# A change to a kernel

A Trainium2 kernel in raw Bass. Each change is traced through the code before it is run; then its result is given, and at the end why.

## The inputs

From the reference program:

~~~python
D_MODEL = 2048
BATCH = 1
SEQ = 256
DEPTH = 1
SGU_WIDTH = D_MODEL // 2
SGU_CHUNK = 128
SGU_GROUPS = 8
SGU_GROUP_DIM = SGU_WIDTH // SGU_GROUPS
HY_WIDTH = D_MODEL // 2
HY_ORDER = 2
HY_SHORT = 3
HY_EMB = 33
HY_BANDS = (HY_EMB - 1) // 2
HY_FILTER_HIDDEN = 64
HY_DIRS = 2
HY_DECAY_TARGET = 1e-2
HY_FAST_DECAY = 0.3
HY_SLOW_DECAY = 1.5
HY_FILTER_INIT_SCALE = 0.05
N_BRANCHES = 2
D_FF = 4 * D_MODEL
IN_WIDTH = 2 * SGU_WIDTH + (HY_ORDER + 1) * HY_WIDTH + N_BRANCHES * D_MODEL
N_MOD = 6
DEEPNORM_ALPHA = (2.0 * DEPTH) ** 0.25
DEEPNORM_BETA = (8.0 * DEPTH) ** -0.25
LN_EPS = 1e-5
DEPTH_2 = 2
PLE_DIM = 256
POOL_EXPAND = 2
E_POOL = POOL_EXPAND * D_MODEL
POOL_WINDOWS = (2, 4, 8, 16)
N_POOL_GROUPS = len(POOL_WINDOWS)
G_POOL = E_POOL // N_POOL_GROUPS
N_HEADS = D_MODEL // 128
Q_RANK = 512
KV_RANK = 512
NOPE_DIM = 128
ROPE_DIM = 64
V_DIM = 128
QK_DIM = NOPE_DIM + ROPE_DIM
E_MLA = N_HEADS * V_DIM
ROPE_THETA = 10000.0
Q_BLOCK = 128
NEG_INF = -1e30
def setup_inputs(seed=0):
    out = dict(first_inputs(seed))
    for name, value in second_inputs(seed + 1).items():
        if name != "x":
            out[name + "_2"] = value
    return out
def setup_inputs(seed=0):
    import zlib
    import numpy as np
    out = dict(_drawn_inputs(seed))
    spreads = {}
    factors = {'b_ada': 4.589,
     'b_in': 8.0,
     'sgu_ln_g': 8.0,
     'sgu_ln_b': 8.0,
     'sgu_b': 8.0,
     'hy_conv_b': 8.0,
     'hy_w1': 5.372,
     'hy_b1': 8.0,
     'hy_w2': 4.528,
     'hy_b2': 8.0,
     'hy_freq': 8.0,
     'hy_w3': 4.513,
     'b_o': 4.278,
     'b_m1': 8.0,
     'b_m2': 3.976,
     'post_norm_2': 2.74,
     'pool_scale_2': 3.306,
     'mla_q_norm_2': 5.577,
     'mla_kv_norm_2': 3.804,
     'ple_norm_2': 23.172}
    for name, (base, spread) in spreads.items():
        noise = np.random.default_rng([zlib.crc32(name.encode()), seed]).standard_normal(out[name].shape)
        drawn = base * np.exp(spread * noise) if base else spread * noise
        out[name] = __import__('jax').numpy.asarray(drawn.astype(out[name].dtype))
    for name, factor in factors.items():
        out[name] = (out[name] * factor).astype(out[name].dtype)
    return out
~~~

## The kernel

This version passes the check below. Parts that the changes do not touch are left out, as marked.

~~~python
from contextlib import ExitStack
import math
import numpy as np
import concourse.bass as bass
from concourse import mybir
from concourse.alu_op_type import AluOpType as ALU
F32 = mybir.dt.float32
F32R = mybir.dt.float32r
I32 = mybir.dt.int32
ACT = mybir.ActivationFunctionType
AX = mybir.AxisListType
ds = bass.ds
P = 128
S = 256
D = 2048
KT = D // P
# ... lines 17 to 121 left out
        self.first, self.rounds, self.chunks = first, rounds, chunks
        self.pattern = "".join(f + r for f, r in chunks)
# ... lines 124 to 153 left out
def stages():
# ... lines 155 to 157 left out
    first = 0
    for name, rounds, chunks in STREAM:
# ... lines 160 to 174 left out
def block_kernel(nc, a, out):
    ctx = ExitStack()
    ST = stages()
    def sem(name):
        return ctx.enter_context(nc.semaphore(name))
# ... lines 180 to 185 left out
    res = at("res", 64, [2, D])
    x_hi = at("x_hi", 80, [KT, S], F32R)
    xT = at("xT", 80, [KT, S])
    x_lo = at("x_lo", 96, [KT, S], F32R)
# ... lines 190 to 277 left out
    y_fm = [at(f"y_fm{i}", 190 + 4 * i, [4, S]) for i in range(2)]
    bias_bc = [at(f"bias_bc{i}", kb, [CH]) for i, kb in enumerate((198, 200, 168, 170))]
    ident = at("ident", 202, [P])
# ... lines 281 to 283 left out
    mod = at("mod", 203.5, [6, KT])
# ... lines 285 to 310 left out
    ps = ctx.enter_context(nc.psum_tensor("ps", [P, 8, CH], F32))
    fm_ps = [ps[:, 4 + 2 * g:6 + 2 * g, :].rearrange("p a (b s) -> p (a b) s", s=S) for g in range(2)]
# ... lines 313 to 323 left out
    mod_ready = sem("mod_ready")
    pair_empty = sem("pair_empty")
    fm_full = sem("fm_full")
    fm_empty = sem("fm_empty")
# ... lines 328 to 359 left out
    s_step = sem("s_step")
# ... lines 361 to 385 left out
    gate_stored = [sem(f"gate_stored{i}") for i in range(2)]
    gate_loaded = [sem(f"gate_loaded{i}") for i in range(2)]
    mix_ready = sem("mix_ready")
    mix_turned = sem("mix_turned")
    x_again = sem("x_again")
    normed_ready = sem("normed_ready")
    bias_o_in = sem("bias_o_in")
    ln_in = [sem(f"ln_in{i}") for i in range(2)]
# ... lines 394 to 399 stand in the diff
    tile_full = sem("tile_full")
    tile_scaled = sem("tile_scaled")
    tile_hi = sem("tile_hi")
    tile_lo = sem("tile_lo")
    g2_ready = sem("g2_ready")
    ff_ready = sem("ff_ready")
    ln2_in = sem("ln2_in")
    res_ready = sem("res_ready")
# ... lines 408 to 415 left out
    direct_hi = sem("direct_hi")
# ... lines 417 to 448 left out
    DIRECT = dict(mixed=0, ln1=4, ln2=12, pooled=20, scaled=28, p=36, h=(37, 51), h2=41, q=45, kv=46, o=47)
# ... lines 450 to 453 left out
    def chunk_end(st, i, c):
        pattern = "".join(f + r for f, r in st.chunks[:c + 1])
# ... lines 456 to 497 left out
    def _(sync):
        def load(st, i, j, src):
            slot = st.slot(j)
            kind = st.pattern[j]
# ... lines 502 to 593 left out
        st = ST["in_vu"]
        for j, kind in enumerate(st.pattern):
# ... lines 596 to 612 left out
        st = ST["mix"]
        w = b = 0
        for j, kind in enumerate(st.pattern):
# ... lines 616 to 622 left out
        st = ST["w_o"]
        w = 0
        for j, kind in enumerate(st.pattern):
# ... lines 626 to 656 left out
        def chunks(st, w, col):
# ... lines 658 to 662 left out
        st = ST["pool_g"]
# ... lines 664 to 682 left out
        st = ST["mla_in"]
# ... lines 684 to 710 left out
    def _(pool):
        steps = [0]
        def then(ins):
            steps[0] += 1
            ins.then_inc(g_step, 1)
            pool.wait_ge(g_step, steps[0])
# ... lines 717 to 740 left out
        pool.wait_ge(fm_full, 2)
        load_spec(0)
        pool.wait_ge(mod_ready, 1)
# ... lines 744 to 746 left out
        pool.wait_ge(fm_full, 3)
# ... lines 748 to 750 left out
        for i in range(4):
            if i >= 2:
                pool.wait_ge(mix_ready, i - 1)
            if i < 2:
                pool.wait_ge(fm_full, 4)
# ... lines 756 to 769 left out
        pool.dma_start(res[:], a["x"][0].rearrange("(t p) n -> p t n", p=P)).then_inc(x_again, 16)
        pool.wait_ge(normed_ready, 2)
# ... lines 772 to 775 left out
        pool.wait_ge(fm_empty, 12)
        load_ln(0)
        pool.wait_ge(fm_full, 28)
# ... lines 779 to 782 left out
        pool.wait_ge(half_used, end(ST["m2"]))
        pool.dma_start(ln2_g[:], a["ln2_g"][0].partition_broadcast(P)).then_inc(ln2_in, 16)
        pool.dma_start(ln2_b[:], a["ln2_b"][0].partition_broadcast(P)).then_inc(ln2_in, 16)
        pool.wait_ge(normed_ready, 5)
        pool.dma_start(pool_r[:], a["k_pool"].partition_broadcast(P)).then_inc(pool_in, 16)
        pool.wait_ge(fm_full, 47)
# ... lines 789 to 794 left out
        for b in (0, 2):
            nc.gpsimd.affine_select(out=mask[:, b], in_=mask[:, b], compare_op=ALU.is_ge, fill=NEG, base=0,
                                    pattern=[[-1, P]], channel_multiplier=1).then_inc(mask_ready, 1)
# ... lines 798 to 800 left out
    def _(pe):
        mm = nc.tensor.matmul
        def products(st, i, j, half, kt, hi, lo, banks, first, last, tiles=(0, 1)):
            slot = st.half_slot(j, half)
            pe.wait_ge(lo_split, st.half(i, j) + half + 1)
            for c in range(2):
                wh, wl = (w[slot][:, c * CH:(c + 1) * CH] for w in (w_hi, w_lo))
                k = kt + c if isinstance(kt, int) else kt[0]
                start, stop = (first and c == 0, last and c == 1) if isinstance(kt, int) else (first, last)
                for t in tiles:
                    bank = banks(c, t)
                    xh, xl = (x(k)[:, t * P:(t + 1) * P] if callable(x) else x[:, k, t * P:(t + 1) * P]
                              for x in (hi, lo))
                    mm(bank, xh, wl, start=start, stop=False)
                    mm(bank, xh, wh, start=False, stop=False)
                    ins = mm(bank, xl, wh, start=False, stop=stop)
            if 1 in tiles:
                ins.then_inc(half_used, 1)
            elif last and half == 1:
                ins.then_inc(first_done, 1)
        def idle_turns(bank, n):
            for _ in range(n):
                nc.tensor.transpose(ps[:, bank, 0:P], ident[:], ident[:])
        def pair(m):
            return lambda c, t: ps[:, 2 * m + t, :]
        def chunk(st, i, c, m, m_static, hi, lo, kts=KT, middle=None, early=None):
# ... lines 827 to 840 left out
        def units(st, i, m, hi, lo, which, tiles=(0, 1), c=0, ready=None):
            base = sum(len(f + r) for f, r in st.chunks[:c])
            loads = [base + j for j, kind in enumerate("".join(st.chunks[c])) if kind == "w"]
# ... lines 844 to 850 left out
        def split_units(st, i, m, hi, lo, which, c=0, ready=None):
            units(st, i, m, hi, lo, which[:-2], c=c, ready=ready)
            for t in range(2):
                units(st, i, m, hi, lo, which[-2:], (t,), c=c, ready=ready)
        def turned_chunk(st, m, g, turn_q, hi, lo, ahead=False):
            for q in range(2):
                if q or not ahead:
                    turn_q(q)
            pe.wait_ge(pair_empty, m - 1)
            for u in range(4):
                pe.wait_ge(fm_empty, g + u - 3)
# ... lines 862 to 893 stand in the diff
            turn_tile_0(g)
            idle_turns(2 * (m % 2) + 1, 10)
            def tile_0(half):
                pe.wait_ge(tile_lo, half + 1)
                products(st, 0, loads[0], half, 2 * half, x_hi, x_lo, pair(m % 2), half == 0, False, (0,))
            def normed_turn(q):
                pe.wait_ge(normed_ready, n + q + 1)
                turn(g + q, res, q)
            def unit_half(u, half, tiles=(0, 1)):
                if half:
                    pe.wait_ge(fm_empty, g + u - 3)
                else:
                    pe.wait_ge(normed_half, n + u + 1)
                products(st, 0, loads[u], half, 4 * u + 2 * half, x_hi, x_lo, pair(m % 2), u + half == 0,
# ... lines 908 to 914 stand in the diff
            unit_half(0, 1, (1,))
            unit_half(1, 0)
            normed_turn(2)
            unit_half(1, 1)
            normed_turn(3)
            for u in (2, 3):
                unit_half(u, 0)
                unit_half(u, 1)
# ... lines 923 to 955 left out
        def turn(g, src, q, slot=None):
            slot = g % 2 if slot is None else slot
            if not isinstance(g, int) or g >= 6:
                pe.wait_ge(fm_empty, g - 5)
            for k in range(4):
                for t in range(2):
                    ins = nc.tensor.transpose(fm_ps[slot][:, k, t * P:(t + 1) * P],
                                              src[:, t, (4 * q + k) * P:(4 * q + k + 1) * P], ident[:])
            ins.then_inc(fm_full, 1)
        def turn_heads(g, q):
            pe.wait_ge(fm_empty, g - 5)
# ... lines 967 to 970 left out
            ins.then_inc(fm_full, 1)
# ... lines 972 to 1003 left out
        st = ST["first"]
        def group_half(q, c, half, first=None, last=None):
# ... lines 1006 to 1008 left out
        def group_unit(q, c, first=None, last=None):
# ... lines 1010 to 1067 left out
        st = ST["in_vu"]
# ... lines 1069 to 1071 left out
        st = ST["in_h"]
# ... lines 1073 to 1083 left out
        st = ST["in_h2"]
# ... lines 1085 to 1089 left out
        def turn_signal(n):
            b, o = n // 2, n % 2
            if n == 0:
                pe.wait_ge(fm_empty, 2)
# ... lines 1094 to 1102 left out
        def forward(n):
            pe.wait_ge(tm_lo, n + 1)
            if n == 0:
                pe.wait_ge(mod_ready, 1)
# ... lines 1107 to 1126 left out
        def turn_back(n):
# ... lines 1128 to 1132 left out
            ins.then_inc(fm_full if n % 2 else hy_i, 1)
        st = ST["in_g"]
# ... lines 1135 to 1144 left out
        st = ST["mix"]
        pe.wait_ge(fm_empty, 2)
        for i in range(4):
# ... lines 1148 to 1150 left out
            if i == 1:
                pe.wait_ge(ada_added, 16 * 2)
                pe.wait_ge(fm_empty, 4)
# ... lines 1154 to 1157 left out
            if i:
                pe.wait_ge(mod_ready, 2)
                pe.wait_ge(mix_ready, i)
                turn(8 + i - 1, mixed[(i - 1) % 2], 0)
        st = ST["w_o"]
        def mixed_turned(u):
            pe.wait_ge(fm_empty, 5 + u)
        pe.wait_ge(pair_empty, 25)
        units(st, 0, 26, x_hi, x_lo, range(2), ready=mixed_turned)
        pe.wait_ge(mix_ready, 4)
        turn(11, mixed[1], 0)
        units(st, 0, 26, x_hi, x_lo, range(2, 4), ready=mixed_turned)
        for c in (1, 2, 3):
            pe.wait_ge(pair_empty, 26 + c - 1)
# ... lines 1172 to 1189 stand in the diff
                        pe.wait_ge(pair_empty, n + 30)
                        turn(n + 15, ff_stage[1 - c], 0, slot=(1 + c) % 2)
            return body
        rounds(pe, st, m1_round(st, 0))
        rounds(pe, ST["m1b"], m1_round(ST["m1b"], 8))
        st = ST["m2"]
        def m2_chunk(c, which, many=units):
            many(st, c, 46 + c, x_hi, x_lo, which, ready=lambda u: pe.wait_ge(fm_lo, 7 + 16 * c + u))
# ... lines 1198 to 1203 left out
        pe.wait_ge(fm_empty, 28)
# ... lines 1205 to 1211 left out
        st = ST["pool_u"]
# ... lines 1213 to 1226 left out
        def pool_g_round(i):
            pe.wait_ge(fm_empty, i * 2 + 34)
# ... lines 1229 to 1243 left out
        st = ST["pool_out"]
# ... lines 1245 to 1249 left out
        pe.wait_ge(fm_empty, 47)
# ... lines 1251 to 1255 left out
        ins.then_inc(fm_full, 1)
        units(st, 0, 74, pooled_hi, pooled_lo, range(2, 7))
        pe.wait_ge(fm_empty, 48)
# ... lines 1259 to 1262 left out
        pe.wait_ge(fm_empty, 49)
# ... lines 1264 to 1271 left out
        st = ST["mla_in"]
        pe.wait_ge(pair_empty, 85)
        for u in range(4):
            pe.wait_ge(fm_empty, 54 + u)
# ... lines 1276 to 1282 left out
        st = ST["k_pe"]
        pe.wait_ge(pair_empty, 87)
        for half in range(2):
# ... lines 1286 to 1311 left out
        pe.wait_ge(fm_empty, 58)
# ... lines 1313 to 1376 left out
        pe.wait_ge(fm_empty, 59)
# ... lines 1378 to 1385 left out
        st = ST["mla_g"]
# ... lines 1387 to 1401 left out
        st = ST["w_out"]
        pe.wait_ge(pair_empty, 106)
        for u in range(4):
# ... lines 1405 to 1407 left out
            pe.wait_ge(fm_empty, 60 + u)
# ... lines 1409 to 1418 left out
    def _(act):
        steps = [0]
        def then(ins):
            steps[0] += 1
            ins.then_inc(s_step, 1)
            act.wait_ge(s_step, steps[0])
# ... lines 1425 to 1427 left out
        def round_half(st, i, j, half):
# ... lines 1429 to 1434 left out
            nc.scalar.copy(by_ktile(st, w_hi[st.half_slot(j, half)][:, 0:n]), raw_half(st, j, half)).then_inc(hi_split, 1)
# ... lines 1436 to 1445 left out
        def run(st, i, hook, before=None, tail=None):
# ... lines 1447 to 1460 left out
        def no(i, c):
            pass
        def direct(g, hi, scale=None, slot=None):
            act.wait_ge(fm_full, g - 3)
            bank = fm_ps[g % 2 if slot is None else slot]
            if scale is None:
                ins = nc.scalar.copy(hi, bank)
            else:
# ... lines 1469 to 1474 stand in the diff
                act.wait_ge(mod_ready, 4)
            for k in range(2):
                n = 4 * q + k
                ins = nc.scalar.activation(y_fm[q % 2][:, k, s], fm_ps[g % 2][:, k, s], ACT.Identity,
                                           scale=scale[:, n:n + 1], bias=bias[:, n:n + 1])
            then(ins)
            nc.scalar.copy(x_hi[:, 4 * q:4 * q + 2, s], y_fm[q % 2][:, 0:2, s]).then_inc(direct_hi, 1)
            act.wait_ge(y_ready, q + 1 if g < 16 else q + 5)
            nc.scalar.copy(x_hi[:, 4 * q + 2:4 * q + 4, s], y_fm[q % 2][:, 2:4, s]).then_inc(direct_hi, 1)
        def affine(scale, bias, q):
# ... lines 1485 to 1499 left out
        nc.scalar.activation(hid_dif[HID:P, :], hid_arg[HID:P, :], ACT.Sin, scale=-1.0).then_inc(hid_sin, 1)
        def spectrum_out(it, m):
            act.wait_ge(spec_mm, 2 * it + m + 1)
            bank = spec_bank(it, m)
            nc.scalar.copy(spec_out[it][:, 2 * m:2 * m + 2], ps[:, bank:bank + 2, :]).then_inc(spec_copied, 1)
# ... lines 1505 to 1508 left out
        def columns_load():
# ... lines 1510 to 1514 left out
            act.dma_start(ident[:], a["k_ident"]).then_inc(ident_in, 16)
        def group_hi(q, half):
# ... lines 1517 to 1521 left out
            for k in (2 * half, 2 * half + 1):
                n = 4 * q + k
                ins = nc.scalar.activation(y_fm[q % 2][:, k], xT[:, n], ACT.Identity, scale=mod[:, 1, n:n + 1],
                                           bias=mod[:, 0, n:n + 1])
# ... lines 1526 to 1530 left out
        st = ST["first"]
# ... lines 1532 to 1562 left out
        nc.scalar.copy(part_u[:], ps[:, 6:8, :]).then_inc(part_kept, 1)
# ... lines 1564 to 1578 left out
        def round_dft(m):
# ... lines 1580 to 1583 left out
            nc.scalar.copy(dft_hi[:, m:m + 2, :, part], dft[:, m:m + 2, :, part]).then_inc(dft_round, 1)
# ... lines 1585 to 1587 left out
        def conv_center(n):
# ... lines 1589 to 1601 left out
            for ct in range(4):
                ins = nc.scalar.activation(hy[n // 3][:, n % 3, ct], z[:, ct], ACT.Identity,
                                           scale=conv_column("w", n, ct, 1), bias=conv_column("b", n, ct))
# ... lines 1605 to 1616 left out
        st = ST["in_h"]
# ... lines 1618 to 1632 left out
        def inverse_copy(n):
            act.wait_ge(inv_mm, n + 1)
            nc.scalar.copy(y_tm[:], ps[:, 4:6, :]).then_inc(inv_kept, 1)
        def in_g(i, c):
            n = 2 * i + c
            if n == 0:
                act.wait_ge(fm_full, 2)
                for q in range(2):
                    nc.scalar.copy(ya_hi[:, 4 * q:4 * q + 4, :], fm_ps[q]).then_inc(fm_hi, 1)
                conv_center(5)
            else:
                if c:
                    act.wait_ge(hy_f, i + 1)
                    nc.scalar.copy(hy_odd[:], ps[:, 5:8:2, :]).then_inc(odd_copied, 1)
# ... lines 1647 to 1651 left out
        def signal_copy(n):
            act.wait_ge(tm_full, n + 1)
            nc.scalar.copy(hy_hi[:], ps[:, 6:8, :]).then_inc(tm_ready, 1)
        def round_products(n):
            for m in range(2):
# ... lines 1657 to 1660 left out
                nc.scalar.copy(prod_hi[m][:], prod_re[:] if m == 0 else spec[:, 2:4]).then_inc(hy_round, 1)
        def yb_round(b):
            act.wait_ge(hy_gated, 2 * b + 2)
            nc.scalar.copy(hy_r[b][:, 1], hy[b][:, 0]).then_inc(fm_hi, 1)
        st = ST["in_g"]
# ... lines 1666 to 1669 left out
        def mix_hook(_, c):
# ... lines 1671 to 1674 left out
            elif c == 3:
                act.wait_ge(ada_summed, 2)
                act.wait_ge(mod_ready, 1)
                nc.scalar.copy(acc[0][:], ps[:, 4:8, :].rearrange("p a n -> p (a n)")).then_inc(mod_ready, 1)
            elif c % 2 == 0 and c >= 4:
                mixed_operand(c // 2 - 2)
        def mixed_operand(i):
            direct(8 + i, x_hi[:, 4 * i:4 * i + 4])
        run(ST["mix"], 0, mix_hook)
        run(ST["w_o"], 0, lambda i, c: mixed_operand(2) if c == 0 else warm_root() if c == 3 else None,
            tail=lambda i, c: mixed_operand(3) if c == 0 else None)
        def root_of_tile(t, known, done, count):
            act.wait_ge(known, count)
# ... lines 1688 to 1700 stand in the diff
        def relu2(n, c):
            wait_apart(act, fm_full, n + 13)
            if isinstance(n, int) and n == 0:
                act.wait_ge(fm_empty, 12)
            for k in range(4):
                ins = nc.scalar.activation(ff[:, ds(n * 4 + k, 1)], fm_ps[c][:, k:k + 1], ACT.Relu,
                                           bias=fm_a[:, ds(n * 4 + k, 1)])
            ins.then_inc(fm_empty, 1)
            wait_apart(act, fm_empty, n + 13)
            nc.scalar.activation(ff[:, ds(n * 4, 4)], ff[:, ds(n * 4, 4)], ACT.Square).then_inc(ff_ready, 1)
        def ln_operand(g, q, scale, bias):
# ... lines 1712 to 1719 stand in the diff
            if isinstance(i, int) and i == 0:
                run_at(ST["m1a"], 0, {4: m1_start, 6: ln_operand(12, 2, mod[:, 4], mod[:, 5]),
                                      8: ln_operand(12, 3, mod[:, 4], mod[:, 5])})
            else:
                run(ST["m1a"], i, m1_hook(0))
        rounds(act, ST["m1a"], m1a_round)
        rounds(act, ST["m1b"], lambda i: run(ST["m1b"], i, m1_hook(8)))
        def ff_round(c, u):
            if c == 0:
                act.wait_ge(ff_ready, u + 1)
            nc.scalar.copy(x_hi[:, 4 * (u % 4):4 * (u % 4) + 4], ff[:, 4 * u:4 * u + 4]).then_inc(fm_hi, 1)
# ... lines 1731 to 1738 left out
        def gate2_copy():
            act.wait_ge(ada_summed, 4)
            nc.scalar.copy(acc[0][:], ps[:, 4:8, :].rearrange("p a n -> p (a n)")).then_inc(g2_ready, 1)
        run_at(ST["m2"], 0, ff_rounds(0, {2: lambda: relu2(14, 0), 4: lambda: relu2(15, 1), 8: gate2_copy}))
        for c in (1, 2, 3):
            run_at(ST["m2"], c, ff_rounds(c, {8: warm_root} if c == 3 else {}))
        def pool_u_hook(i, c):
            n = i * 2 + c
            if n >= 3:
                pool_round(n - 3)
        def pool_copy(n):
            act.wait_ge(fm_full, 33 + n)
            nc.scalar.copy(pool_src[2 if n == 7 else n % 2][:], fm_ps[n % 2]).then_inc(fm_empty, 1)
        def pool_round(n):
            act.wait_ge(pooled, n + 1)
# ... lines 1754 to 1760 stand in the diff
                h_squares(0, n, 0, squares_out)
        def h_squares(which, c, ready, junk):
            act.wait_ge(res_ready, ready + c + 1)
            for t in range(2):
                nc.scalar.activation(junk[:, t, cols(c)], res[:, t, cols(c)], ACT.Square,
                                     accum_out=h_ss[:, which, t, c:c + 1]).then_inc(h_sq, 1)
        def root_of_sum(k):
            act.wait_ge(rms_sum, k + 1)
            nc.scalar.activation(rms[:, k, 1], rms[:, k, 0], ACT.Sqrt, scale=1.0 / D, bias=eps[:, 0:1]) \
                .then_inc(rms_root, 1)
        run_at(ST["pool_u"], 0, {1: lambda: root_of_tile(0, var_first, std_first, 1), 3: tile_operand, 4: pool_start, 6: ln_operand(32, 2, mod[:, 0], mod[:, 1]),
# ... lines 1772 to 1776 left out
        def pool_sigmoid(i, c):
# ... lines 1778 to 1783 left out
            for t in range(2):
                ins = nc.scalar.activation(pool_gate[:, t], ps[:, 2 + t, :], ACT.Sigmoid,
                                           scale=rms[:, RMS_X2, 2, t:t + 1])
# ... lines 1787 to 1817 left out
        def proj_copy(layer, n):
# ... lines 1819 to 1822 left out
            nc.scalar.copy(proj[layer][:, :, cols(n)], ps[:, 2 * (m % 2):2 * (m % 2) + 2, :]).then_inc(pair_empty, 1)
        def h_operand(layer, q):
            hi = (x2_hi, x_hi)[layer]
# ... lines 1826 to 1828 left out
        def gate_sigmoid(layer, c, tiles=(0, 1)):
# ... lines 1830 to 1838 left out
            for t in tiles:
                ins = nc.scalar.activation(gate_sig_tm[c % 2][:, t], pair_bank(m, t), ACT.Sigmoid,
                                           scale=rms[:, RMS_H[layer], 2, t:t + 1])
# ... lines 1842 to 1931 left out
        def head_exp(h):
# ... lines 1933 to 1935 left out
            for t in range(2):
                blocks = slice(t, 2 * t + 1)
                nc.scalar.activation(prob[h % 2][:, blocks], score[h % 2][:, blocks], ACT.Exp,
                                     bias=sm_max[:, h % 4, t:t + 1], accum_out=sm_sum[:, h % 4, t:t + 1]) \
# ... lines 1940 to 1959 left out
        def mla_sigmoid(c):
# ... lines 1961 to 1964 left out
            for t in range(2):
                ins = nc.scalar.activation(mla_sig[c][:, t], pair_bank(m, t), ACT.Sigmoid,
                                           scale=rms[:, RMS_H2, 2, t:t + 1])
# ... lines 1968 to 1988 left out
    def _(dve):
        steps = [0]
        tt, tsc, stt = nc.vector.tensor_tensor, nc.vector.tensor_scalar, nc.vector.scalar_tensor_tensor
        def then(ins):
            steps[0] += 1
            ins.then_inc(v_step, 1)
            dve.wait_ge(v_step, steps[0])
# ... lines 1996 to 2004 left out
        def run_at(st, i, hooks, ada=None):
# ... lines 2006 to 2018 left out
        def add_ada(st, i, j, block_n, kk):
            dve.wait_ge(raw_full[st.slot(j)], st.landed(i, j))
            done = st.before("a", i, j)
# ... lines 2022 to 2028 left out
        def run(st, i, hook, ada=None, before=None, tail=None):
# ... lines 2030 to 2047 left out
        def direct_rest(g, d, hi, lo, scale=None):
# ... lines 2049 to 2068 left out
        def hidden(layer):
            dve.wait_ge(hid_mm, layer + 1)
            part = slice(0, P if layer else HID)
            bias, freq = hid_cols[part, layer:layer + 1], hid_cols[part, 2:3]
# ... lines 2073 to 2122 left out
        def out_of_pair(done, m, out_):
# ... lines 2124 to 2128 left out
            bias = bias_bc[slot][:].unsqueeze(1).to_broadcast([P, 2, CH])
            bank = 2 * m if m < 4 else 2 * (m % 2)
            if m == 3:
                dve.wait_ge(part_kept, 1)
                then(tt(part_u[:], part_u[:], bias, ALU.add))
                bias = part_u[:]
            tt(out_, ps[:, bank:bank + 2, :], bias, ALU.add).then_inc(pair_empty, 1)
        def vu_out(m):
            done = first_half(3, m, 1) if m < 3 else end(ST["in_vu"])
# ... lines 2138 to 2313 left out
        def signal_rest(n):
            if n == 0:
                dve.wait_ge(conv_done, 6)
                dve.wait_ge(ada_summed, 1)
                nc.vector.tensor_copy(mod[:, 2], ps[:, 4, 0:KT]).then_inc(mod_ready, 1)
            dve.wait_ge(tm_ready, n + 1)
            tt(hy_lo[:], ps[:, 6:8, :], hy_hi[:].bitcast(F32), ALU.subtract).then_inc(tm_lo, 1)
        def products_rest(n):
            for m in range(2):
                dve.wait_ge(hy_round, 2 * n + m + 1)
                src = prod_re[:] if m == 0 else spec[:, 2:4]
                tt(prod_lo[m][:], src, prod_hi[m][:].bitcast(F32), ALU.subtract).then_inc(hy_split, 1)
        def regate(n):
            b, o = n // 2, n % 2
            if o:
                dve.wait_ge(fm_full, 3 + b)
# ... lines 2330 to 2336 left out
            if o:
                ins.then_inc(fm_empty, 1)
                dve.wait_ge(fm_empty, 3 + b)
# ... lines 2340 to 2342 left out
        def yb_rest(b):
            dve.wait_ge(fm_hi, 7 + b)
            tt(hy_r[b][:, 2], hy[b][:, 0], hy_r[b][:, 1].bitcast(F32), ALU.subtract).then_inc(fm_lo, 1)
        def in_g(i, c):
            n = 2 * i + c
            if n == 0:
                for q in range(2):
                    dve.wait_ge(fm_hi, 5 + q)
                    tt(ya_lo[:, 4 * q:4 * q + 4, :], fm_ps[q], ya_hi[:, 4 * q:4 * q + 4, :].bitcast(F32), ALU.subtract) \
                        .then_inc(fm_empty, 1)
# ... lines 2353 to 2359 left out
        st = ST["in_g"]
# ... lines 2361 to 2365 left out
        st = ST["mix"]
        def mix_out(i, branch):
# ... lines 2368 to 2370 left out
            if branch == 0:
                dve.wait_ge(gate_loaded[n], 32 * (i // 2 + 1))
                if i >= 2:
                    dve.wait_ge(fm_full, 3 + i)
                tt(mixed[n][:], banks, gate_in[n][:, 0], ALU.mult).then_inc(pair_empty, 1)
            else:
                tt(mix_b[:], banks, gate_in[n][:, 1], ALU.mult).then_inc(pair_empty, 1)
                dve.wait_ge(pair_empty, 18 + 2 * i + 2)
                tt(mixed[n][:], mixed[n][:], mix_b[:], ALU.add).then_inc(mix_ready, 1)
# ... lines 2380 to 2396 left out
        def branch_add(which, st, c, tiles=(0, 1), between=None):
            part = slice(tiles[0], tiles[-1] + 1)
            wait_chunk(dve, st, c, tiles[-1])
            m = M_LN[which] + c
            gate = acc[0][:, cols(c)]
            ins = tt(tmp[:, part], ps[:, 2 * (m % 2):2 * (m % 2) + 2, :][:, part],
                     gate.unsqueeze(1).to_broadcast([P, len(tiles), CH]), ALU.mult)
            if tiles[-1]:
                ins.then_inc(pair_empty, 1)
                dve.wait_ge(pair_empty, m + 1)
            else:
                then(ins)
            then(tt(res[:, part, cols(c)], res[:, part, cols(c)], tmp[:, part], ALU.add))
            if between:
                between()
            for t in tiles:
                ins = nc.vector.bn_stats(stats[:, t, c, :], res[:, t, cols(c)])
            if c == 3:
                then(ins)
                for t in tiles:
                    ins = nc.vector.bn_aggr(mv[:, t], stats[:, t].rearrange("p a b -> p (a b)"))
                if tiles[-1]:
                    ins.then_inc(var_ready, 1)
                elif which:
                    ins.then_inc(var_first, 1)
        def o_prepare(c):
            if c == 0:
                dve.wait_ge(mod_ready, 2)
# ... lines 2425 to 2442 left out
        def normalize(q):
            for t in range(2):
                part = res[:, t, cols(q)]
                ins = tsc(part, part, mv[:, t, 0:1], rstd[:, 1, t:t + 1], ALU.subtract, ALU.mult)
            ins.then_inc(normed_ready, 1)
        def normalize_tile(q, t):
            part = res[:, t, cols(q)]
            return tsc(part, part, mv[:, t, 0:1], rstd[:, 1, t:t + 1], ALU.subtract, ALU.mult)
        def inverse_of_tile(t, done, count):
            dve.wait_ge(done, count)
            then(nc.vector.reciprocal(rstd[:, 1, t:t + 1], rstd[:, 0, t:t + 1]))
# ... lines 2454 to 2469 stand in the diff
                n = 4 * q + k
                ins = tsc(y_fm[q % 2][:, k, s], fm_ps[g % 2][:, k, s], scale[:, n:n + 1], bias[:, n:n + 1],
                          ALU.mult, ALU.add)
            ins.then_inc(y_ready, 1)
        def affine_rest(q, d, s=slice(0, S)):
            for k, done in ((0, normed_half), (2, fm_empty)):
                dve.wait_ge(direct_hi, d + 2 * q + 1 + k // 2)
                part = slice(4 * q + k, 4 * q + k + 2)
                tt(x_lo[:, part, s], y_fm[q % 2][:, k:k + 2, s], x_hi[:, part, s].bitcast(F32), ALU.subtract) \
                    .then_inc(done, 1)
        def copy_pair(st, i, c, slot, to, free=None):
            dve.wait_ge(half_used, chunk_end(st, i, c))
            if free is not None:
                dve.wait_ge(fm_full, free)
# ... lines 2484 to 2496 left out
        def ln1_first(q):
            affine_first(12 + q, q, mod[:, 4], mod[:, 5])
        def ln1_rest(q):
            affine_rest(q, DIRECT["ln1"])
        def first_norm():
            branch_add(0, ST["w_o"], 3, (1,))
            inv_std(1)
            for q in range(2):
                normalize(q)
            dve.wait_ge(ada_summed, 3)
            dve.wait_ge(mod_ready, 2)
            tsc(mod[:, 3], ps[:, 0, 0:KT], 1.0, None, ALU.add).then_inc(mod_ready, 1)
            dve.wait_ge(mod_ready, 3)
            tt(mod[:, 4], mod[:, 3], fm_b[:, COL["ln1_g"]:COL["ln1_g"] + KT], ALU.mult)
# ... lines 2511 to 2518 stand in the diff
            normalize(2)
        def m1a_round(i):
            ada = lambda i, n: (5, i * 4 + n)
            if isinstance(i, int) and i == 0:
                run_at(ST["m1a"], 0, {0: lambda: branch_add(0, ST["w_o"], 3, (0,)), 2: first_norm, 3: second_norm,
                                      4: lambda: normalize(3), 5: lambda: ln1_first(2), 6: lambda: ln1_rest(2),
                                      7: lambda: ln1_first(3), 8: lambda: ln1_rest(3),
                                      12: lambda: m1_out(ST["m1a"], 0, 0, 0)}, ada)
# ... lines 2527 to 2530 left out
        def ff_rest(c, u):
            dve.wait_ge(fm_hi, 9 + 16 * c + u)
            s = 4 * (u % 4)
            tt(x_lo[:, s:s + 4], ff[:, 4 * u:4 * u + 4], x_hi[:, s:s + 4].bitcast(F32), ALU.subtract).then_inc(fm_lo, 1)
# ... lines 2535 to 2543 left out
        def ff_prepare(c):
# ... lines 2545 to 2547 left out
            gain, shift, bias = (lnp[c % 2][:, n] for n in range(3))
# ... lines 2549 to 2552 left out
            tt(part, part, wide(shift), ALU.add).then_inc(prep_done, 1)
# ... lines 2554 to 2564 left out
        def pool_rest(n):
            dve.wait_ge(direct_hi, DIRECT["pooled"] + n + 1)
            then(tt(pooled_lo[:, 4 * n:4 * n + 4], pool_val[:], pooled_hi[:, 4 * n:4 * n + 4].bitcast(F32), ALU.subtract))
        def pool_levels(n, levels):
            if 0 in levels:
                dve.wait_ge(fm_empty, 33 + n)
# ... lines 2571 to 2577 left out
        def pool_mean(n):
# ... lines 2579 to 2584 left out
            stt(out=pool_val[:, :, w - 1:S], in0=pool_sum[:, :, w - 1:S], scalar=1.0 / w, in1=u[:, :, w - 1:S],
                op0=ALU.mult, op1=ALU.subtract).then_inc(pooled, 1)
# ... lines 2587 to 2596 left out
        def pool_u_out(n):
            dve.wait_ge(half_used, chunk_end(ST["pool_u"], n // 2, n % 2))
            if n >= 2:
                dve.wait_ge(fm_full, 31 + n)
            for t in range(2):
                ins = tsc(u_stage[n % 2][:, t], pair_bank(n, t), rms[:, RMS_X2, 2, t:t + 1], None, ALU.mult)
            ins.then_inc(pair_empty, 1)
        def ln2_first(q):
            affine_first(32 + q, q, mod[:, 0], mod[:, 1])
        def ln2_rest(q):
# ... lines 2607 to 2620 stand in the diff
            normalize(2)
        def x2_out(n):
            if n == 0:
                dve.wait_ge(ln2_in, 32)
            dve.wait_ge(fm_full, 29 + n)
            part = res[:, :, cols(n)]
            then(tt(part, part, wide(ln2_g[:, cols(n)]), ALU.mult))
            tt(part, part, wide(ln2_b[:, cols(n)]), ALU.add).then_inc(res_ready, 1)
# ... lines 2629 to 2651 left out
        def pool_product(i, c):
# ... lines 2653 to 2655 left out
            if not isinstance(n, int) or n >= 2:
                dve.wait_ge(fm_full, n + 39)
# ... lines 2658 to 2663 left out
        def pool_g_hook(i, c):
# ... lines 2665 to 2675 left out
            if c == 1:
                if i == 0:
                    dve.wait_ge(fm_full, 40)
# ... lines 2679 to 2717 left out
        def h_rest(layer, q):
            hi, lo = ((x2_hi, x2_lo), (x_hi, x_lo))[layer]
# ... lines 2720 to 2724 left out
        def gate_add(layer, c, tiles=(0, 1)):
            dve.wait_ge(pair_empty, M_GATE[layer] + c + 1 + (tiles == (1,)))
# ... lines 2727 to 2729 left out
            tt(res[:, part, cols(c)], res[:, part, cols(c)], gated, ALU.add).then_inc(res_ready, 1)
# ... lines 2731 to 2799 left out
        def rotate(x1, x2, cos, sin, scratch, done=None):
# ... lines 2801 to 2897 left out
        def o_rest(q):
            hi, lo = (x_hi[:, 4 * q:4 * q + 4], x_lo[:, 4 * q:4 * q + 4]) if q else (o0_hi[:], o0_lo[:])
# ... lines 2900 to 2926 left out
~~~

## The check

Each version is built for the chip and then run in the instruction-level simulator with its race detector on. The run must end, and the outputs must be finite and agree with the reference within bounds. A version can fail by a data race, a semaphore race, a deadlock, NaN or inf, wrong values, a read of memory that it has not written, or a refusal by the build. The simulator fills memory that was never written with NaN and refuses most reads of bytes that still belong to an earlier tile. The race detector takes semaphore waits and drains, with what follows from them, as order. Queue order serves between TensorE's matmuls and transposes, except in the row-tile case below; on another engine it does not order a compute instruction's write after an earlier compute instruction's read, whatever the distance. It also counts as data races, when nothing orders them, two engines on one PSUM bank and 32-partition quadrant, reads included; two matmuls from different row tiles of one tiling mode into one bank and quadrant; and two Pool instructions in which different Q7 cores both read or both write the same 16 partitions, the cores being counted from each operand's start partition. A wait on an engine's compute instruction covers its earlier compute instructions. Most reads of SBUF or PSUM bytes last written under another tensor's name are refused, padding included.

## Change 1, to the kernel above

~~~diff
--- before.py
+++ after.py
@@ -394,6 +394,9 @@
     prep_done = sem("prep_done")
     y_ready = sem("y_ready")
     normed_half = sem("normed_half")
+    pair_scaled = sem("pair_scaled")
+    pair_hi = sem("pair_hi")
+    pair_lo = sem("pair_lo")
     var_first = sem("var_first")
     std_first = sem("std_first")
     normed_first = sem("normed_first")
@@ -862,32 +865,46 @@
                 units(st, 0, m, hi, lo, (u,))
                 if u < 2:
                     turn_q(u + 2)
-        def normed_chunk(st, m, g, turn_q, first):
-            pattern = "".join(st.chunks[0])
-            loads = [j for j, kind in enumerate(pattern) if kind == "w"]
+        def turn_apart(g, t):
+            for k in range(4):
+                ins = nc.tensor.transpose(fm_ps[g % 2][:, 2 * (k % 2) + k // 2, t * P:(t + 1) * P],
+                                          res[:, t, k * P:(k + 1) * P], ident[:])
+            return ins
+        def first_tiles_chunk(st, m, g):
+            loads = [j for j, kind in enumerate("".join(st.chunks[0])) if kind == "w"]
+            def normed_turn(q):
+                pe.wait_ge(normed_ready, q + 1)
+                turn(g + q, res, q)
+            def unit_half(u, half, tiles=(0, 1)):
+                if tiles == (0,):
+                    pe.wait_ge(pair_lo, half + 1)
+                elif half:
+                    pe.wait_ge(fm_empty, g + u - 3)
+                else:
+                    pe.wait_ge(normed_half, u + 1)
+                products(st, 0, loads[u], half, 4 * u + 2 * half, x_hi, x_lo, pair(m % 2), u + half == 0,
+                         u + half == 4, tiles)
             pe.wait_ge(pair_empty, m - 1)
-            for q in range(2):
-                turn_q(q)
-            idle_turns(2 * (m % 2) + 1, 8)
-            for u in range(4):
-                for half in range(2):
-                    if half:
-                        pe.wait_ge(fm_empty, g + u - 3)
-                    else:
-                        pe.wait_ge(normed_half, first + u + 1)
-                    products(st, 0, loads[u], half, 4 * u + 2 * half, x_hi, x_lo, pair(m % 2), u + half == 0,
-                             u + half == 4)
-                if u < 2:
-                    turn_q(u + 2)
-        def turn_tile(g, q, t):
-            for k in range(4):
-                ins = nc.tensor.transpose(fm_ps[g % 2][:, k, t * P:(t + 1) * P],
-                                          res[:, t, (4 * q + k) * P:(4 * q + k + 1) * P], ident[:])
-            return ins
+            pe.wait_ge(fm_empty, g - 5)
+            pe.wait_ge(normed_ready, 1)
+            turn_apart(g, 0)
+            turn_apart(g, 1).then_inc(fm_full, 1)
+            normed_turn(1)
+            idle_turns(2 * (m % 2) + 1, 4)
+            for t in range(2):
+                unit_half(0, 0, (t,))
+                unit_half(0, 1, (t,))
+            unit_half(1, 0)
+            normed_turn(2)
+            unit_half(1, 1)
+            normed_turn(3)
+            for u in (2, 3):
+                unit_half(u, 0)
+                unit_half(u, 1)
         def turn_tile_0(g):
             pe.wait_ge(fm_empty, g - 5)
             pe.wait_ge(normed_first, 1)
-            turn_tile(g, 0, 0).then_inc(tile_full, 1)
+            turn_apart(g, 0).then_inc(tile_full, 1)
         def tiles_apart_chunk(st, m, g, n):
             loads = [j for j, kind in enumerate("".join(st.chunks[0])) if kind == "w"]
             pe.wait_ge(pair_empty, m - 1)
@@ -908,7 +925,7 @@
                          u + half == 4, tiles)
             tile_0(0)
             pe.wait_ge(normed_ready, n + 1)
-            turn_tile(g, 0, 1).then_inc(fm_full, 1)
+            turn_apart(g, 1).then_inc(fm_full, 1)
             tile_0(1)
             normed_turn(1)
             unit_half(0, 0, (1,))
@@ -1172,18 +1189,13 @@
             (units if c < 3 else split_units)(st, 0, 26 + c, x_hi, x_lo, range(4), c=c)
         pe.wait_ge(pair_empty, 29)
         ada_sum(4, 0)
-        def turn_normed(g, q, n):
-            pe.wait_ge(normed_ready, n + q + 1)
-            turn(g + q, res, q)
         st = ST["m1a"]
-        def turn_first(q):
-            turn_normed(12, q, 0)
         def m1_round(st, before):
             def body(i):
                 for c in range(2):
                     n = i * 2 + (before + c)
                     if isinstance(n, int) and n == 0:
-                        normed_chunk(st, 30, 12, turn_first, 0)
+                        first_tiles_chunk(st, 30, 12)
                     else:
                         chunk(st, i, c, n + 30, c, x_hi, x_lo)
                     if not isinstance(n, int) or n > 0:
@@ -1469,6 +1481,13 @@
                 for k in range(4):
                     ins = nc.scalar.activation(hi[:, k], bank[:, k], ACT.Copy, scale=scale[:, k:k + 1])
             ins.then_inc(direct_hi, 1)
+        def operand_pairs(g, t, scale, bias, scaled, hi):
+            s = slice(t * P, (t + 1) * P)
+            for k in (0, 2):
+                then(nc.scalar.activation(y_fm[0][:, k, s], fm_ps[g % 2][:, k // 2, s], ACT.Identity,
+                                          scale=scale[:, k:k + 1], bias=bias[:, k:k + 1]))
+                act.wait_ge(*scaled[k // 2])
+                nc.scalar.copy(x_hi[:, k:k + 2, s], y_fm[0][:, k:k + 2, s]).then_inc(hi, 1)
         def direct_affine(g, q, scale, bias, s=slice(0, S)):
             act.wait_ge(fm_full, g - 3)
             if g == 12:
@@ -1688,13 +1707,7 @@
             nc.scalar.activation(rstd[:, 0, t:t + 1], mv[:, t, 1:2], ACT.Sqrt, bias=eps[:, 1:2]).then_inc(done, 1)
         def tile_operand():
             act.wait_ge(tile_full, 1)
-            for k in range(2):
-                ins = nc.scalar.activation(y_fm[0][:, k, 0:P], fm_ps[0][:, k, 0:P], ACT.Identity,
-                                           scale=mod[:, 0, k:k + 1], bias=mod[:, 1, k:k + 1])
-            then(ins)
-            nc.scalar.copy(x_hi[:, 0:2, 0:P], y_fm[0][:, 0:2, 0:P]).then_inc(tile_hi, 1)
-            act.wait_ge(tile_scaled, 1)
-            nc.scalar.copy(x_hi[:, 2:4, 0:P], y_fm[0][:, 2:4, 0:P]).then_inc(tile_hi, 1)
+            operand_pairs(32, 0, mod[:, 0], mod[:, 1], ((tile_scaled, 1), (tile_scaled, 2)), tile_hi)
         def root_of_var(n):
             act.wait_ge(var_ready, n + 1)
             nc.scalar.activation(rstd[:, 0], mv[:, :, 1], ACT.Sqrt, bias=eps[:, 1:2]).then_inc(std_ready, 1)
@@ -1712,8 +1725,11 @@
             return lambda: direct_affine(g + q, q, scale, bias)
         def m1_start():
             root_of_var(1)
-            for q in range(2):
-                direct_affine(12 + q, q, mod[:, 4], mod[:, 5])
+            act.wait_ge(fm_full, 9)
+            act.wait_ge(mod_ready, 4)
+            operand_pairs(12, 0, mod[:, 4], mod[:, 5], ((pair_scaled, 1), (pair_scaled, 2)), pair_hi)
+            operand_pairs(12, 1, mod[:, 4], mod[:, 5], ((pair_scaled, 3), (y_ready, 1)), direct_hi)
+            direct_affine(13, 1, mod[:, 4], mod[:, 5])
         def m1_hook(base):
             return lambda i, c: relu2(i * 2 + (base + c - 2), c)
         def m1a_round(i):
@@ -1754,7 +1770,8 @@
             nc.scalar.copy(pooled_hi[:, 4 * n:4 * n + 4], pool_val[:]).then_inc(direct_hi, 1)
         def pool_start():
             root_of_tile(1, var_ready, std_ready, 3)
-            direct_affine(32, 0, mod[:, 0], mod[:, 1], slice(P, S))
+            act.wait_ge(fm_full, 29)
+            operand_pairs(32, 1, mod[:, 0], mod[:, 1], ((tile_scaled, 3), (y_ready, 5)), direct_hi)
             direct_affine(33, 1, mod[:, 0], mod[:, 1])
         def x2_squares(c):
             for n in (c, c + 1):
@@ -2454,16 +2471,16 @@
         def first_tile_norm():
             inverse_of_tile(0, std_first, 1)
             normalize_tile(0, 0).then_inc(normed_first, 1)
-        def tile_blocks():
-            dve.wait_ge(tile_full, 1)
-            for k in (2, 3):
-                ins = tsc(y_fm[0][:, k, 0:P], fm_ps[0][:, k, 0:P], mod[:, 0, k:k + 1], mod[:, 1, k:k + 1],
-                          ALU.mult, ALU.add)
-            ins.then_inc(tile_scaled, 1)
-        def tile_rest(k):
-            dve.wait_ge(tile_hi, 1 + k // 2)
-            tt(x_lo[:, k:k + 2, 0:P], y_fm[0][:, k:k + 2, 0:P], x_hi[:, k:k + 2, 0:P].bitcast(F32), ALU.subtract) \
-                .then_inc(tile_lo, 1)
+        def pair_blocks(g, t, scale, bias, scaled):
+            s = slice(t * P, (t + 1) * P)
+            for k in (1, 3):
+                tsc(y_fm[0][:, k, s], fm_ps[g % 2][:, 2 + k // 2, s], scale[:, k:k + 1], bias[:, k:k + 1], ALU.mult, ALU.add) \
+                    .then_inc(scaled[k // 2], 1)
+        def pair_rest(k, t, hi, count, done):
+            s = slice(t * P, (t + 1) * P)
+            dve.wait_ge(hi, count)
+            tt(x_lo[:, k:k + 2, s], y_fm[0][:, k:k + 2, s], x_hi[:, k:k + 2, s].bitcast(F32), ALU.subtract) \
+                .then_inc(done, 1)
         def affine_first(g, q, scale, bias, s=slice(0, S)):
             dve.wait_ge(fm_full, g - 3)
             for k in (2, 3):
@@ -2511,8 +2528,13 @@
             then(tt(mod[:, 5], mod[:, 3], fm_b[:, COL["ln1_b"]:COL["ln1_b"] + KT], ALU.mult))
             tt(mod[:, 5], mod[:, 5], mod[:, 2], ALU.add).then_inc(mod_ready, 1)
             dve.wait_ge(mod_ready, 4)
-            ln1_first(0)
-            ln1_rest(0)
+            dve.wait_ge(fm_full, 9)
+            pair_blocks(12, 0, mod[:, 4], mod[:, 5], (pair_scaled, pair_scaled))
+            pair_rest(0, 0, pair_hi, 1, pair_lo)
+            pair_rest(2, 0, pair_hi, 2, pair_lo)
+            pair_blocks(12, 1, mod[:, 4], mod[:, 5], (pair_scaled, y_ready))
+            pair_rest(0, 1, direct_hi, DIRECT["ln1"] + 1, normed_half)
+            pair_rest(2, 1, direct_hi, DIRECT["ln1"] + 2, fm_empty)
         def second_norm():
             ln1_first(1)
             ln1_rest(1)
@@ -2607,14 +2629,17 @@
             affine_rest(q, DIRECT["ln2"])
         def third_norm():
             dve.wait_ge(fm_empty, 28)
-            tile_blocks()
-            branch_add(1, ST["m2"], 3, (1,), lambda: tile_rest(0))
-            tile_rest(2)
+            dve.wait_ge(tile_full, 1)
+            pair_blocks(32, 0, mod[:, 0], mod[:, 1], (tile_scaled, tile_scaled))
+            branch_add(1, ST["m2"], 3, (1,), lambda: pair_rest(0, 0, tile_hi, 1, tile_lo))
+            pair_rest(2, 0, tile_hi, 2, tile_lo)
             inverse_of_tile(1, std_ready, 3)
             normalize_tile(0, 1).then_inc(normed_ready, 1)
             normalize(1)
-            affine_first(32, 0, mod[:, 0], mod[:, 1], slice(P, S))
-            affine_rest(0, DIRECT["ln2"], slice(P, S))
+            dve.wait_ge(fm_full, 29)
+            pair_blocks(32, 1, mod[:, 0], mod[:, 1], (tile_scaled, y_ready))
+            pair_rest(0, 1, direct_hi, DIRECT["ln2"] + 1, normed_half)
+            pair_rest(2, 1, direct_hi, DIRECT["ln2"] + 2, fm_empty)
         def fourth_norm():
             ln2_first(1)
             ln2_rest(1)
~~~

### Trace

1. Hunks in order.
   - Semaphores: `pair_scaled`, `pair_hi` and `pair_lo` are added.
   - PE: `normed_chunk` and `turn_tile` go. `turn_apart` (new placement in `fm_ps[g % 2]`) and `first_tiles_chunk` (m=30, g=12, banks 0/1 for products, 4..7 for turns) come. `turn_tile_0` and `tiles_apart_chunk` (g=32) use `turn_apart`.
   - PE, m1a: `turn_normed` and `turn_first` go, and the call changes.
   - ACT: `operand_pairs` is added. `tile_operand`, `m1_start` and `pool_start` use it on `y_fm[0]`, `x_hi[0:4]` and `fm_ps[0]`.
   - DVE: `pair_blocks` and `pair_rest` replace `tile_blocks` and `tile_rest`. `first_norm` and `third_norm` use them.

2. PSUM placement. `fm_ps[0]` covers `ps[:, 4:6]` with two 256-wide blocks per 512-wide bank, so slots 0,1 lie in bank 4 and slots 2,3 in bank 5. `2 * (k % 2) + k // 2` gives k=0→0, k=1→2, k=2→1, k=3→3. ACT reads `fm_ps[g % 2][:, k // 2, s]` for k=0,2: slots 0,1, bank 4, holding blocks 0 and 2. DVE reads `2 + k // 2` for k=1,3: slots 2,3, bank 5, holding blocks 1 and 3. Values and scale columns match, and the two readers never share a bank.

3. Do other readers of g=12 or g=32 expect the old placement? In the printed lines q=0 is consumed only by `operand_pairs` and `pair_blocks`, for both tiles. `turn(g + q, ...)` with q=1..3 keeps the straight placement and is read by `direct_affine` and `affine_first` at slot k. Both groups pair consistently.

4. `y_fm` and `x_hi` for k=0. ACT writes `y_fm[0][:, 0, s]` inside `then`, so it is complete. It then waits `scaled[0]`, which DVE's k=1 `tsc` raised, and copies blocks 0:2. For k=2: block 2 by ACT, block 3 by DVE, `scaled[1]`, copy of 2:4. DVE's `tt` reads block 1, its own write, with no direct self-wait. Is that read-after-write ordered? `dve.wait_ge(hi, count)` follows ACT's copy, which followed the wait on DVE's `tsc`. The order comes round through ACT, and holds for block 3 too.

5. Counts for ln1. DVE: `pair_blocks(12, 0)` takes `pair_scaled` to 1 and 2; `(12, 1)` takes it to 3 and `y_ready` to 1. ACT waits 1, 2, 3, `y_ready` 1, in that order. Next `direct_affine(13, 1)` waits `y_ready` 2, from `ln1_first(1)`. `pair_hi` reaches 2 from tile 0. `direct_hi` starts at 4 and gets 5 and 6 from tile 1, which DVE waits as `DIRECT["ln1"] + 1` and `+ 2`. Then 7 and 8 come from q=1, equal to `d + 2 * q + 1 + k // 2`. `normed_half` and `fm_empty` get one increment each for q=0, as `affine_rest` gave.

6. Counts for ln2. `tile_scaled` 1, 2 for tile 0, then 3 and `y_ready` 5 (four from ln1, one here). ACT waits exactly `(tile_scaled, 3), (y_ready, 5)`. `tile_hi` 1, 2 and `tile_lo` 1, 2 fit `tile_0(half)` waiting `half + 1`. `direct_hi` 13 and 14 fit `DIRECT["ln2"]` = 12. Each of these semaphores has one incrementing engine, so no wait can be met by a rival increment.

7. Removed waits. `direct_affine(12, ...)` held `fm_full` 9 and `mod_ready` 4. `m1_start` now issues both before reading `mod[:, 4]` and the bank. `affine_first` held `fm_full` g-3. `first_norm` has `fm_full` 9 and `third_norm` has 29. `pool_start` has `fm_full` 29. `normed_chunk` waited `pair_empty` 29 and, through `turn`, `fm_empty` 7 and 8; the new chunk waits 29, `g - 5` = 7, and 8 inside `turn(13, ...)`.

8. PE writes against readers. Turn 12 writes banks 4,5 for both tiles before raising `fm_full`, so tile 1's write cannot meet tile 0's reads. In g=32 tile 1 is turned after `normed_ready` n+1. DVE raises that after `pair_rest(2, 0, tile_hi, 2, ...)`, hence after ACT's bank 4 reads and DVE's own bank 5 reads, which `tile_scaled` 2 made ACT wait for. Turn 14 reuses banks 4,5 after `fm_empty` 9, raised by `pair_rest(2, 1, direct_hi, 6, fm_empty)`. Clear.

9. Product banks. m=30 is even, so banks 0 and 1; `idle_turns` writes bank 1. DVE's branch for m=29 reads banks 2,3, and `pair_empty` 29 frees banks 0,1. DVE also reads `ps[:, 0, 0:KT]` for `mod[:, 3]`. Could a product in bank 0 meet it? The first product waits `pair_lo` 1, and DVE raises that after waiting `mod_ready` 3 and 4. Closed by those waits. Bank 1 is not in that read.

10. Products by hand. (0,0,(0,)): `start` on bank 0, k=0,1, `pair_lo` 1. (0,1,(0,)): k=2,3, `pair_lo` 2. (0,0,(1,)): `start` on bank 1, `normed_half` 1. (0,1,(1,)): `fm_empty` 9. (1,0): k=4,5, both tiles, `normed_half` 2. (1,1): k=6,7, `fm_empty` 10. Last is (3,1): k=14,15, `fm_empty` 12, and only there is `u + half == 4`, so `stop`. Tile 0 alone raises neither `half_used` nor `first_done`, as `last` is false. Each half raises `half_used` once, in order: eight in all.

11. Write-after-read on `y_fm[0]`. ACT now writes block 2 and DVE block 1, a swap of owners. For ln1, `fm_full` 9 follows DVE's `normed_ready`, which follows `inv_std(1)`; ACT raised `std_ready` in `root_of_var(1)`, covering older ACT work. Where `inv_std` waits is left out, but it needs that root. At g=14 both writers wait `fm_full` 11, behind `fm_empty` 9, behind every q=0 read (ACT's copies through `direct_hi` 6). At g=32 `tile_full` is behind `normed_first`, itself behind `std_first`, so old reads on both engines are covered. Tile 0 and tile 1 use disjoint columns.

12. `x_hi` and `x_lo` overwritten for ln1 tile 0: the w_o matmuls that read them are earlier on PE than turn 12, and both writers wait `fm_full` 9. For ln2 they wait `tile_full`, later than the printed m2 work.

13. Does anything form a cycle? ACT in `m1_start` needs `var_ready` 2, `mod_ready` 4, `pair_scaled` and `y_ready` 1 (`first_norm`), `fm_full` 9 and 10 (PE after `normed_ready` 1 and 2, in `first_norm`), and `y_ready` 2 (`second_norm`, hook 3). `first_norm` needs only ACT's copies. PE reaches turn 13 without needing any product. Turn 14 now stands behind `unit_half(1, 0)`, which needs `normed_half` 2, raised in `second_norm`, and `lo_split` of `loads[1]` half 0. DVE first wants turn 14 at hook 5. The unit of the hook index is left out; if it is halves, half 2 is split before 5, and loads would be earlier still. Tile 1 frees half 0 only after half 1 is split, so two half slots must exist; `tiles_apart_chunk` shows the same need. No cycle appears in the printed lines.

14. `third_norm`: ACT now waits `tile_scaled` 1 before its first copy. DVE issues both `tsc` before `branch_add`, whose `between` waits `tile_hi` 1. The wait chain runs forward only.

15. Legality. ACT and DVE may read PSUM and write SBUF; no Pool operand appears; transposes of fp32 into fp32 are as in `turn`. The Trainium skill (PSUM page) says a transpose clears written bits, not data, so two blocks in one bank survive. Three semaphores join a total that is left out. Leftover callers of removed names could only stand in omitted lines.

16. Weighing: no fault follows from the printed lines. The riskiest access is DVE's subtraction reading `y_fm[0]` block 1 or 3 just after its own `tsc`, closed by `dve.wait_ge(hi, count)` behind ACT's `act.wait_ge(*scaled[k // 2])`. Remaining doubt lies in hook placement and the slot ring. The forecast is that the version passes.

Verdict before the run: it passes the check (chance of passing: 90 in 100).

### Result

The version passed the check. It also gave the right result on a Trainium2 chip.

## Why change 1 passed

A near version failed with a data race:

~~~text
PsumBankConflict: PSUM bank conflict (core 0): Activation READ(ps) and the earlier DVE READ(ps) both use PSUM bank 4, partitions 0-31, and nothing orders them: the earlier instruction is DVE instruction #599 and engine Activation is only synchronized with DVE instructions through #598.
[cut]
~~~

From that version to this one:

~~~diff
--- before.py
+++ after.py
@@ -866,4 +866,9 @@
                 if u < 2:
                     turn_q(u + 2)
+        def turn_apart(g, t):
+            for k in range(4):
+                ins = nc.tensor.transpose(fm_ps[g % 2][:, 2 * (k % 2) + k // 2, t * P:(t + 1) * P],
+                                          res[:, t, k * P:(k + 1) * P], ident[:])
+            return ins
         def first_tiles_chunk(st, m, g):
             loads = [j for j, kind in enumerate("".join(st.chunks[0])) if kind == "w"]
@@ -881,5 +886,8 @@
                          u + half == 4, tiles)
             pe.wait_ge(pair_empty, m - 1)
-            normed_turn(0)
+            pe.wait_ge(fm_empty, g - 5)
+            pe.wait_ge(normed_ready, 1)
+            turn_apart(g, 0)
+            turn_apart(g, 1).then_inc(fm_full, 1)
             normed_turn(1)
             idle_turns(2 * (m % 2) + 1, 4)
@@ -894,13 +902,8 @@
                 unit_half(u, 0)
                 unit_half(u, 1)
-        def turn_tile(g, q, t):
-            for k in range(4):
-                ins = nc.tensor.transpose(fm_ps[g % 2][:, k, t * P:(t + 1) * P],
-                                          res[:, t, (4 * q + k) * P:(4 * q + k + 1) * P], ident[:])
-            return ins
         def turn_tile_0(g):
             pe.wait_ge(fm_empty, g - 5)
             pe.wait_ge(normed_first, 1)
-            turn_tile(g, 0, 0).then_inc(tile_full, 1)
+            turn_apart(g, 0).then_inc(tile_full, 1)
         def tiles_apart_chunk(st, m, g, n):
             loads = [j for j, kind in enumerate("".join(st.chunks[0])) if kind == "w"]
@@ -923,5 +926,5 @@
             tile_0(0)
             pe.wait_ge(normed_ready, n + 1)
-            turn_tile(g, 0, 1).then_inc(fm_full, 1)
+            turn_apart(g, 1).then_inc(fm_full, 1)
             tile_0(1)
             normed_turn(1)
@@ -1482,5 +1485,5 @@
             s = slice(t * P, (t + 1) * P)
             for k in (0, 2):
-                then(nc.scalar.activation(y_fm[0][:, k, s], fm_ps[g % 2][:, k, s], ACT.Identity,
+                then(nc.scalar.activation(y_fm[0][:, k, s], fm_ps[g % 2][:, k // 2, s], ACT.Identity,
                                           scale=scale[:, k:k + 1], bias=bias[:, k:k + 1]))
                 act.wait_ge(*scaled[k // 2])
@@ -2472,5 +2475,5 @@
             s = slice(t * P, (t + 1) * P)
             for k in (1, 3):
-                tsc(y_fm[0][:, k, s], fm_ps[g % 2][:, k, s], scale[:, k:k + 1], bias[:, k:k + 1], ALU.mult, ALU.add) \
+                tsc(y_fm[0][:, k, s], fm_ps[g % 2][:, 2 + k // 2, s], scale[:, k:k + 1], bias[:, k:k + 1], ALU.mult, ALU.add) \
                     .then_inc(scaled[k // 2], 1)
         def pair_rest(k, t, hi, count, done):
~~~

The easiest place to break was the split of one q=0 turn between two engines. ACT now scales blocks 0 and 2, DVE blocks 1 and 3, and nothing orders ACT's first read against DVE's. `fm_ps[0]` puts slots 0,1 in bank 4 and slots 2,3 in bank 5. In `turn_apart`, `2 * (k % 2) + k // 2` sends blocks 0,2 to slots 0,1 and blocks 1,3 to slots 2,3. ACT's `k // 2` stays in bank 4 and DVE's `2 + k // 2` in bank 5, for both tiles.

The near version kept block k in slot k and read `fm_ps[g % 2][:, k, s]` on both engines. The message reports an ACT read and the earlier DVE read #599, both in bank 4, with ACT synchronized only through #598. Likely the pair is DVE's block 1 against ACT's block 0; the message does not name the tile or turn. The deciding rule, in the check's text and the skill's PSUM page, is that two engines may not use one bank and quadrant unordered, reads included. The skill measured read against read as a real collision on trn2. The near version on a chip: not run.

The trace in hindsight. The forecast was right. Step 2 decided it by placing ACT in bank 4 and DVE in bank 5.

Step 13 is false in "`first_norm` needs only ACT's copies": it also waits `dve.wait_ge(fm_full, 9)`, `ada_summed` 3 and `mod_ready`, and runs `inv_std(1)`. No cycle follows from the added waits shown.

The counts of steps 5 to 8 and 10 recount as stated. Step 11 rested on the unprinted `inv_std`, and step 13 guessed at the hook unit and took its slot need from `tiles_apart_chunk`. Step 15 left the semaphore total and leftover callers open. The pass settles these for this build. Step 16 ranked the `y_fm[0]` subtraction as riskiest, while the near run broke at the bank split.

To carry over. When a change hands alternate blocks of one PSUM turn to two engines with no order between their reads, map each block's slot to its bank for both engines, and check that the transposes write the same permutation that the readers index.
